# A change to a kernel

A Trainium2 kernel in raw Bass. Each change is traced through the code before it is run; then its result is given, and at the end why.

## The inputs

From the reference program:

~~~python
D_MODEL = 1024
BATCH = 1
SEQ = 1024
DEPTH = 1
DEC_BATCH = 8
DEC_SEQ = 4
PAST_LEN = 1024
PAGE_SIZE = 128
MLA_HEADS = 8
MLA_NOPE = 64
MLA_ROPE = 32
MLA_V = 64
MLA_Q_LORA = 256
MLA_KV_LORA = 128
MLA_SCALE = (MLA_NOPE + MLA_ROPE) ** -0.5
Q_BLOCK = 128
RET_HEADS = 4
RET_DK = 128
RET_DV = 128
RET_CHUNK = 128
N_EXPERTS = 64
N_GROUPS = 8
TOPK_GROUPS = 4
TOP_K = 6
EXPERT_FF = 256
SHARED_FF = 256
ROUTED_SCALE = 2.5
MOE_BLOCK = 128
ROPE_BASE = 10000.0
LN_EPS = 1e-5
RMS_EPS = 1e-6
DEEPNORM_ALPHA = (2 * DEPTH) ** 0.25
DEEPNORM_BETA = (8 * DEPTH) ** -0.25
IN_SPLITS = (MLA_Q_LORA, MLA_KV_LORA, MLA_ROPE, RET_HEADS * RET_DK, RET_HEADS * RET_DK,
             RET_HEADS * RET_DV, RET_HEADS * RET_DV, D_MODEL, D_MODEL)
IN_WIDTH = sum(IN_SPLITS)
kernel_name = 'hybrid_mla_retention_moe_deepnorm_step'
~~~

The reference program's inputs, by name, type and shape:

~~~text
x_prompt: float32 [1, 1024, 1024]
x_sample: float32 [8, 4, 1024]
cache_ckv: float32 [80, 128, 128]
cache_krope: float32 [80, 128, 32]
state_ret: float32 [8, 4, 128, 128]
page_table: int32 [8, 8]
w_in: float32 [1024, 4512]
q_norm_g: float32 [256]
w_q_up: float32 [256, 768]
kv_norm_g: float32 [128]
w_uk: float32 [128, 512]
w_uv: float32 [128, 512]
ret_gn_g: float32 [512]
w_mla_o: float32 [512, 1024]
w_ret_o: float32 [512, 1024]
w_out: float32 [1024, 1024]
ln1_g: float32 [1024]
ln1_b: float32 [1024]
w_router: float32 [1024, 64]
router_bias: float32 [64]
w_exp_gate: float32 [64, 1024, 256]
w_exp_up: float32 [64, 1024, 256]
w_exp_down: float32 [64, 256, 1024]
w_sh_gate: float32 [1024, 256]
w_sh_up: float32 [1024, 256]
w_sh_down: float32 [256, 1024]
ln2_g: float32 [1024]
ln2_b: float32 [1024]
~~~

## The kernel

This version passes the check below. Parts that the changes do not touch are left out, as marked.

~~~python
from contextlib import ExitStack
import concourse.bass as bass
from concourse import mybir
ALU = mybir.AluOpType
ACT = mybir.ActivationFunctionType
F32 = mybir.dt.float32
F32R = mybir.dt.float32r
I32 = mybir.dt.int32
U32 = mybir.dt.uint32
AX = mybir.AxisListType
P = 128
D = 1024
KD = D // P
NT = 9
# ... lines 15 to 19 left out
XT = 1056
TC = XT // 3
QL, KVL, ROPE, NOPE, VD, HEADS = 256, 128, 32, 64, 64, 8
HALF = ROPE // 2
S = 1024
DB, DQ = 8, 4
N_PHYS = 80
PAST = 1024
NE, TOPK, FF = 64, 6, 256
LIST = (NE + 1) * TOK
OVER = 52
BK_STEPS = 34
ALPHA = 2.0 ** 0.25
# ... lines 33 to 36 left out
NS = DB * DQ
# ... lines 38 to 42 left out
def project(nc, passed, x_hi, x_lo, gw_sb, gw_in, gates, rot, rot_in, a_rot, ident, id_in, a_ident, xT, w_in, w_gate, proj):
    with ExitStack() as ctx:
# ... lines 45 to 59 left out
        ps = ctx.enter_context(nc.psum_tensor("ps", [P, 4, 512], F32))
# ... lines 61 to 254 left out
def attention(nc, passed, mixT, oT, pages, early, ident, ckv, krp, nxt, a, proj, retT, gateT):
    with ExitStack() as ctx:
        sb = lambda n, s, d=F32: ctx.enter_context(nc.sbuf_tensor("t_" + n, s, d))
        sem = lambda n: nc.alloc_semaphore("t_" + n)
# ... lines 259 to 283 left out
        turned = sb("turned", [P, 16, 512])
        turned_flat = turned[:].rearrange("p a b -> p (a b)")
        cq = turned_flat[:, 0:NT * QL].rearrange("p (t c) -> p t c", t=NT)
        rt = turned_flat[:, NT * (QL + KVL):NT * (QL + KVL) + 4 * TC].rearrange("p (a s c) -> p a s c", a=2, s=2)
# ... lines 288 to 326 left out
        after = lambda m: first[m] + n_groups(m)
# ... lines 328 to 425 left out
        def _(dve):
# ... lines 427 to 439 left out
            for c in range(3):
                at = slice(c * TC, (c + 1) * TC)
                for r in range(2):
# ... lines 443 to 450 left out
                    for j in range(4):
                        part = slice(32 * j, 32 * j + 32)
# ... lines 453 to 526 left out
        def _(act):
# ... lines 528 to 559 left out
            def expo(m):
# ... lines 561 to 569 left out
                for r, h in enumerate(heads):
                    at = slice(512 * r, 512 * r + (i + 1) * P)
                    ins = s_.activation(prob[:, m % 2, at], slot(m, S)[:, at], ACT.Exp, bias=nmax[:, m % 2, r:r + 1], accum_out=sums[:, h, i:i + 1])
# ... lines 573 to 744 left out
def retention(nc, passed, x_hi, x_lo, gw_sb, gw_in, first, rot, rot_in, ident, id_in, ckv, krp, a, proj, retT, gateT, out_ret_p, out_ret_s, out_ckv_p, out_ckv_s, out_kr_p, out_kr_s):
    with ExitStack() as ctx:
# ... lines 747 to 788 left out
        ps = [ctx.enter_context(nc.psum_tensor(f"r_ps{i}", [P, 512], F32)) for i in range(6)] + gate_ps
# ... lines 790 to 803 left out
        def _(sp):
# ... lines 805 to 830 left out
            for h in range(HR):
# ... lines 832 to 850 left out
                if h == 2:
                    sp.wait_ge(ckv_ok, 1)
                    sp.dma_start(out_ckv_p.rearrange("(t p) c -> p t c", p=P), ckv[:, 0:8, :]).then_inc(lat_out, 16)
                    sp.dma_start(out_ckv_s, ckv[0:NS, 8, :]).then_inc(lat_out, 16)
                    sp.wait_ge(kr_ok, 2)
                    sp.dma_start(out_kr_p.rearrange("(t p) c -> p t c", p=P), krp[:, 0:8, NOPE:]).then_inc(lat_out, 16)
                    sp.dma_start(out_kr_s, krp[0:NS, 8, NOPE:]).then_inc(lat_out, 16)
# ... lines 858 to 869 left out
        def _(pool):
# ... lines 871 to 879 left out
            for h in range(HR):
# ... lines 881 to 885 left out
                pool.wait_ge(turned, 6 * h)
# ... lines 887 to 897 left out
                g.tensor_tensor(kds[:], kr[0:NS, 8:9, :].broadcast_to([NS, DB, P]), cols[0:NS, 1:1 + DB].unsqueeze(2).broadcast_to([NS, DB, P]), ALU.mult).then_inc(k_dec, 1)
# ... lines 899 to 904 left out
        def _(dve):
# ... lines 906 to 911 left out
            def rotate(h):
# ... lines 913 to 920 left out
                dve.wait_ge(turned, 6 * h)
# ... lines 922 to 927 left out
            def swish(h):
                for c in range(3):
# ... lines 930 to 932 left out
                    v.tensor_tensor(srg[:, h % 2, at], srg[:, h % 2, at], ps[6 + u % 2][:, 0:TC], ALU.mult).then_inc(srg_ok, 1)
# ... lines 934 to 967 left out
            for h in range(HR):
# ... lines 969 to 985 left out
                v.tensor_tensor(qd_own, qT[:, S:S + NS].rearrange("p (b q) -> p b q", b=DB), qdec[:, S:S + NS].rearrange("p (b q) -> p b q", b=DB), ALU.mult).then_inc(qs_ok, 1)
# ... lines 987 to 990 left out
                v.tensor_tensor(attT_s[:], ps[4][0:NS, 0:NS], dmask_s[:], ALU.mult).then_inc(att_ok, 1)
                dve.wait_ge(state_out, h * 32)
                for n in range(8):
# ... lines 994 to 1001 left out
                    if n == 3:
                        for g in range(2):
                            dve.wait_ge(kv_mm, h * 4 + 2 + g)
                            ins = v.scalar_tensor_tensor(st_out[:, 4 * g:4 * g + 4, :].rearrange("p b n -> p (b n)"), st_in[:, 4 * g:4 * g + 4, :].rearrange("p b n -> p (b n)"), cols[:, 10:11], ps[g][:], ALU.mult, ALU.add)
                        ins.then_inc(sto_ok, 1)
                        split(CH * h + 3)
                split(CH * h + 4)
                for n in range(NT):
# ... lines 1010 to 1017 left out
                    else:
                        dve.wait_ge(os_mm, h + 1)
                        v.bn_stats(bst[0:NS, n, :], ps[4][0:NS, P:2 * P]).then_inc(dv, 1)
# ... lines 1021 to 1031 left out
        def _(act):
            s_ = nc.scalar
            def rounded(n):
                if n < NCH:
                    act.wait_ge(gw_in[n % 2], 16 * (n // 2) + 16)
                    act.wait_ge(g_mm, 3 * max(n - 1, 0))
                    s_.copy(gw_hi[:, n % 2], gw_sb[:, n % 2]).then_inc(gw_rounded, 1)
            def unit(h, u):
# ... lines 1040 to 1043 left out
                if i == 0:
                    if c == 0 and h >= 2:
                        act.wait_ge(r_ev, 3 * (h - 1))
                    s_.activation(srg[:, h % 2, at], bank, ACT.Sigmoid).then_inc(sig_ok, 1)
# ... lines 1048 to 1051 left out
                s_.activation(g_out[:, m % 2, at], bank, ACT.Sigmoid).then_inc(g_ev, 1)
# ... lines 1053 to 1055 left out
            for h in range(HR):
# ... lines 1057 to 1062 left out
                for g in range(6):
                    dst, part = (qT, kT)[g // 3], g % 3
                    w = 512 if part < 2 else P
                    act.wait_ge(turned, h * 6 + g + 1)
                    s_.copy(dst[:, part * 512:part * 512 + w], ps[g % 2][:, 0:w]).then_inc(ev, 1)
# ... lines 1068 to 1090 left out
        def _(pe):
# ... lines 1092 to 1118 left out
            for h in range(HR):
# ... lines 1120 to 1124 left out
                for g in range(6):
                    src, part = (qr, kr)[g // 3], g % 3
# ... lines 1127 to 1136 left out
                    mm.then_inc(turned, 1)
# ... lines 1138 to 1155 left out
                t_.matmul(ps[4][0:NS, 0:NS], kT[:, S:S + NS], qT[:, S:S + NS], start=True, stop=True).then_inc(att_mm, 1)
# ... lines 1157 to 1187 left out
def mixing(nc, passed, mixT, oT, pages, nxt, wo, wo1_in, a, gateT, h_rows, base, tok_list):
    with ExitStack() as ctx:
# ... lines 1190 to 1195 left out
        rT_hi = sb("rT_hi", [P, 4, XT], F32R)
        rT_lo = sb("rT_lo", [P, 4, XT], F32R)
        r_raw, w_raw, sg0, r_in, w_in_s, sg0_in = nxt
        w_hi = sb("w_hi", [P, 2, 8, P], F32R)
        w_lo = sb("w_lo", [P, 2, 8, P], F32R)
        sg = (sg0, sb("sg1", [P, 2, XT]))
        t1 = pages[:, 5632 + 2 * XT:5632 + 2 * XT + 2 * TC].rearrange("p (u n) -> p u n", u=2)
        t2 = pages[:, 4224:4224 + 2 * TC].rearrange("p (u n) -> p u n", u=2)
# ... lines 1204 to 1212 left out
        def _(sp):
# ... lines 1214 to 1222 left out
            sp.dma_start(pages[:, 0:KD * 512].rearrange("p (k n) -> p k n", k=KD), a["w_out"].rearrange("(k p) n -> p k n", p=P)[:, :, 512:D]).then_inc(wo1_in, 16)
            for j in range(2, KD):
                sp.wait_ge(w_hi_ok, 2 * j - 2)
                sp.wait_ge(w_lo_ok, 2 * j - 2)
                sp.dma_start(w_raw[:, j % 2], a["w_mix"][j]).then_inc(w_in_s[j % 2], 16)
# ... lines 1228 to 1231 left out
        def _(pool):
            pool.dma_start(tok_list, a["list_fill"]).then_inc(filled, 16)
            for x in (h_rows, base):
                pool.dma_start(x[XT:TOK, :], a["zero_rows"][0:TOK - XT, :]).then_inc(filled, 16)
# ... lines 1236 to 1238 left out
        def _(act):
            s_ = nc.scalar
            def weights(j, q):
                act.wait_ge(w_in_s[j % 2], 16 * (j // 2) + 16)
                act.wait_ge(b_done, 3 * max(j - 1, 0))
                s_.copy(w_hi[:, j % 2, 4 * q:4 * q + 4], w_raw[:, j % 2, 4 * q:4 * q + 4]).then_inc(w_hi_ok, 1)
            weights(0, 0)
            for k in range(4):
                s_.copy(oT_hi[:, k], oT[:, k]).then_inc(o_hi_ok, 1)
            weights(0, 1)
            act.wait_ge(r_in, 64)
            for k in range(4):
                s_.copy(rT_hi[:, k], r_raw[:, k]).then_inc(r_hi_ok, 1)
# ... lines 1252 to 1256 left out
            for k in range(KD):
                s_.copy(wo_hi[:, k], wo_raw[:, k]).then_inc(wo_hi_ok, 1)
# ... lines 1259 to 1262 left out
        def _(dve):
            v = nc.vector
            def weights(j, q):
                at = slice(4 * q, 4 * q + 4)
# ... lines 1267 to 1271 left out
            def unit(j, c):
                u = 3 * j + c
                at = slice(c * TC, (c + 1) * TC)
# ... lines 1275 to 1278 left out
                v.tensor_tensor(t1[:, u % 2], sg[j % 2][:, 0, at], A[u % 3][:, 0:TC], ALU.mult).then_inc(ta_ok, 1)
                dve.wait_ge(b_done, u + 1)
                v.tensor_tensor(t2[:, u % 2], sg[j % 2][:, 1, at], B[u % 3][:, 0:TC], ALU.mult).then_inc(tb_ok, 1)
# ... lines 1282 to 1308 left out
        def _(pe):
            t_ = nc.tensor
            def part(out, w0, hi, lo, j, c):
                at = slice(c * TC, (c + 1) * TC)
                for k in range(4):
                    for s, (w, x) in enumerate(((w_hi, hi), (w_hi, lo), (w_lo, hi))):
                        mm = t_.matmul(out[:, 0:TC], w[:, j % 2, w0 + k, :], x[:, k, at], start=k == 0 and s == 0, stop=k == 3 and s == 2)
                return mm
            def a_part(j, c):
# ... lines 1318 to 1322 left out
                part(A[u % 3], 0, oT_hi, oT_lo, j, c).then_inc(a_done, 1)
            def b_part(j, c):
# ... lines 1325 to 1329 left out
                part(B[u % 3], 4, rT_hi, rT_lo, j, c).then_inc(b_done, 1)
            def first_part(out, w0, hi, lo, hi_ok, lo_ok, done):
                pe.wait_ge(w_lo_ok, w0 // 4 + 1)
                for k in range(4):
                    pe.wait_ge(hi_ok, k + 1)
                    pe.wait_ge(lo_ok, k + 1)
                    for c in range(3):
                        at = slice(c * TC, (c + 1) * TC)
                        for s, (w, x) in enumerate(((w_hi, hi), (w_hi, lo), (w_lo, hi))):
                            mm = t_.matmul(out[c][:, 0:TC], w[:, 0, w0 + k, :], x[:, k, at], start=k == 0 and s == 0, stop=k == 3 and s == 2)
# ... lines 1340 to 1347 left out
def trunk(nc, passed, begun, mixT, ident, early, wo_parts, m_parts, wb, gu_in, ready, pages, wo1_in, w_d, d_in, a, h_rows, base, tok_list, meta):
    with ExitStack() as ctx:
        sb = lambda n, s, d=F32: ctx.enter_context(nc.sbuf_tensor("m_" + n, s, d))
        sem = lambda n: nc.alloc_semaphore("m_" + n)
        G = 3
        xg, lst, list_u, list_w, g_idx, x_in_e, lists_ok, g_ok, hb_out, z_out = ready
        m_hi, m_lo, z, hb = m_parts
        wo_hi, wo_lo, wo1_hi, wo1_lo = wo_parts
        w_gu = pages[:, 0:KD * 512].rearrange("p (k n) -> p k n", k=KD)
# ... lines 1357 to 1364 stand in the diff
        mhalf = sb("mhalf", [P, 1])
        bias = sb("bias", [P, NE])
        tri = sb("tri", [P, P])
        ones = sb("ones", [P, P])
        iota = sb("iota", [P, NE + 1])
        ebase = sb("ebase", [P, NE])
# ... lines 1371 to 1397 left out
        eqk = sb("eqk", [P, NE])
        bt = sb("bt", [P, 8])
        meta_i = sb("meta_i", [P, 2], I32)
        nblk_i = sb("nblk_i", [P, 1], I32)
        Y, xT, x_turned, xT_act, xT_dve, e_gu_done = begun
        T = ctx.enter_context(nc.psum_tensor("m_T", [P, 2, 512], F32))
# ... lines 1404 to 1413 stand in the diff
        hb_in = [sem(f"hb_in{s}") for s in range(3)]
        block = ctx.enter_context(nc.Block())
        NCONST = 11
        CHOOSE, PLACE = 22, 7
# ... lines 1418 to 1423 stand in the diff
            return slice(t * P, t * P + n_of(t))
        @block.sync
        def _(sp):
            def x_rows(t):
                sp.dma_start(z[0:n_of(t), t % 3, :], a["x"][tok(t), :]).then_inc(x_in_s[t % 3], 16)
            x_rows(0)
# ... lines 1430 to 1436 left out
            sp.dma_start(w_r[:], a["w_router"].rearrange("(k p) n -> p k n", p=P)).then_inc(w_in_s, 16)
            sp.dma_start(w_sd, a["w_sh_down"].rearrange("(k p) n -> p k n", p=P)).then_inc(w_in_s, 16)
            sp.wait_ge(wo1_hi_ok, KD)
            sp.wait_ge(wo1_lo_ok, KD)
            sp.dma_start(w_gu[:, :, 0:256], a["w_sh_gate"].rearrange("(k p) n -> p k n", p=P)).then_inc(w_in_s, 16)
            sp.dma_start(w_gu[:, :, 256:512], a["w_sh_up"].rearrange("(k p) n -> p k n", p=P)).then_inc(w_in_s, 16)
            for t in range(NT):
                sp.wait_ge(h_ok, t + 1)
                sp.dma_start(h_rows[tok(t), :], z[0:n_of(t), t % 3, :]).then_inc(h_out_s[t % 3], 16)
                if t + 3 < NT:
                    sp.wait_ge(turned, 2 * t + 2)
                    sp.wait_ge(h_out_s[t % 3], 16 * (t // 3) + 16)
                    x_rows(t + 3)
            def h_again(t):
                sp.wait_ge(h_out_s[t % 3], 16 * (t // 3) + 16)
                sp.dma_start(hb[0:n_of(t), t % 3, :], h_rows[tok(t), :]).then_inc(hb_in[t % 3], 16)
            for t in range(3):
                h_again(t)
            for n, t in enumerate(ORDER):
                sp.wait_ge(base_ok, n + 1)
                sp.dma_start(base[tok(t), :], again(t)[0:n_of(t), t % 3, :]).then_inc(hb_out[t % 3] if t < 6 else z_out, 16)
# ... lines 1458 to 1461 left out
        def _(pool):
# ... lines 1463 to 1472 left out
            for t in range(NT):
                if t % G == 0:
                    pool.wait_ge(slot_ok, t // G + 1)
                for k in range(TOPK):
                    g.indirect_dma_start(tok_list, bass.IndirectOffsetOnAxis(ap=slot_c[:, t, k:k + 1], axis=0), entry[:, t, k, :], None).then_inc(listed, 16)
            pool.wait_ge(listed, 16 * TOPK * NT)
            pool.dma_start(lst[:].rearrange("e t two -> e (t two)"), tok_list.rearrange("(e t) two -> e (t two)", t=TOK)[0:NE, 0:2 * P]).then_inc(lst_in, 16)
# ... lines 1480 to 1486 left out
        def _(act):
            s_ = nc.scalar
            def rounded(t):
                n = n_of(t)
                act.wait_ge(y_done, max(t - 1, 0))
                s_.copy(m_hi[:, t % 2, :, 0:n], mixT[:, :, tok(t)]).then_inc(m_hi_ok, 1)
            def evac(t):
                n = n_of(t)
                act.wait_ge(m_lo_ok, t + 1)
                for q in range(2):
                    act.wait_ge(turned, 2 * t + q + 1)
                    s_.copy(hT[:, 4 * q:4 * q + 4, tok(t)], T[:, q, :].rearrange("p (k n) -> p k n", k=4)[:, :, 0:n]).then_inc(hT_ok, 1)
            def scores(t):
                n = n_of(t)
                act.wait_ge(r_done, t + 1)
# ... lines 1502 to 1511 stand in the diff
            for k in range(KD):
                s_.copy(wo1_hi[:, k], w_gu[:, k]).then_inc(wo1_hi_ok, 1)
            for t in range(NT):
                if t >= 3:
                    scores(t - 3)
                if t + 2 < NT:
# ... lines 1518 to 1520 left out
            act.wait_ge(y_done, NT)
            for s in range(4):
                act.dma_start(wb[s][:].rearrange("p q k n -> p (q k n)"), a["w_exp_gu"][s]).then_inc(gu_in[s], 16)
            evac(NT - 2)
            scores(NT - 3)
            scores(NT - 2)
# ... lines 1527 to 1534 stand in the diff
            act.wait_ge(x_turned, 1)
            s_.copy(xT[:, 0, 0:4, :].rearrange("p k n -> p (k n)"), Y[1][:, 0, :]).then_inc(xT_act, 1)
            act.wait_ge(meta_out, 32)
        @block.vector
        def _(dve):
            v = nc.vector
            def residue(t):
                n = n_of(t)
                dve.wait_ge(m_hi_ok, t + 1)
                v.tensor_tensor(m_lo[:, t % 2, :, 0:n], mixT[:, :, tok(t)], m_hi[:, t % 2, :, 0:n].bitcast(F32), ALU.subtract).then_inc(m_lo_ok, 1)
            def statistics(t):
# ... lines 1546 to 1548 left out
                v.scalar_tensor_tensor(z[0:n, s, :], z[0:n, s, :], ALPHA, Y[t % 2][0:n].rearrange("p a b -> p (a b)"), ALU.mult, ALU.add).then_inc(z_ok, 1)
                dve.wait_ge(z_ok, t + 1)
                v.bn_stats(bst[0:n, t, 0:6], z[0:n, s, 0:512]).then_inc(st, 1)
                v.bn_stats(bst[0:n, t, 6:12], z[0:n, s, 512:D]).then_inc(st, 1)
                dve.wait_ge(st, 3 * t + 2)
                v.bn_aggr(mv[0:n, t, :], bst[0:n, t, :]).then_inc(st, 1)
                dve.wait_ge(st, 3 * t + 3)
                v.tensor_scalar(col[0:n, t, 0:1], mv[0:n, t, 1:2], LN_EPS, None, ALU.add).then_inc(var_ok, 1)
            def normalised(t):
                n, zt = n_of(t), z[0:n_of(t), t % 3, :]
                v.scalar_tensor_tensor(zt, zt, mv[0:n, t, 0:1], g1[0:n], ALU.subtract, ALU.mult).then_inc(scaled, 1)
# ... lines 1560 to 1566 stand in the diff
                    ins.then_inc(rt, 1)
                    dve.wait_ge(rt, n[0])
                T0 = G * b
                scb = sc[:, T0:T0 + G, :]
                dve.wait_ge(sc_ok, T0 + G)
                link(v.tensor_tensor(sel[:], scb, bias[:].unsqueeze(1).broadcast_to([P, G, NE]), ALU.add))
                for t in range(G):
                    for q in range(8):
                        ins = v.max(top2[:, t, q, :], sel[:, t, 8 * q:8 * q + 8])
                link(ins)
                link(v.tensor_tensor(gs[:], top2[:, :, :, 0], top2[:, :, :, 1], ALU.add))
                for t in range(G):
                    ins = v.max(m8[:, t, :], gs[:, t, :])
                link(ins)
                for t in range(G):
                    ins = v.max_index(i8[:, t, :], m8[:, t, :], gs[:, t, :])
                link(ins)
                link(v.tensor_copy(f4[:], i8[:, :, 0:4]))
# ... lines 1585 to 1590 stand in the diff
                link(v.tensor_scalar(gm[:], gm[:], 1.0, 1e30, ALU.subtract, ALU.mult))
                link(v.tensor_tensor(sel4, sel4, gmb, ALU.add))
                for t in range(G):
                    ins = v.max(m8[:, t, :], sel[:, t, :])
                link(ins)
                for t in range(G):
                    ins = v.max_index(i8[:, t, :], m8[:, t, :], sel[:, t, :])
                link(ins)
# ... lines 1599 to 1604 stand in the diff
                link(v.tensor_tensor(cnt[:], cnt[:], valid[:, T0:T0 + G].unsqueeze(2).broadcast_to([P, G, NE]), ALU.mult))
                link(v.tensor_tensor(cum[:, 1, :], cum[:, 0, :], cnt[:, 0, :], ALU.add))
                link(v.tensor_tensor(cum[:, 2, :], cum[:, 1, :], cnt[:, 1, :], ALU.add))
                link(v.tensor_tensor(cum[:, 3, :], cum[:, 2, :], cnt[:, 2, :], ALU.add))
                for t in range(G):
                    at = slice(t * TOPK, (t + 1) * TOPK)
                    ins = v.tensor_tensor(prod[:, at, :], oh[:, at, :], sc[:, T0 + t, :].unsqueeze(1).broadcast_to([P, TOPK, NE]), ALU.mult)
                link(ins)
                link(v.tensor_reduce(w6[:].rearrange("p t k -> p (t k)"), prod[:], AX.X, ALU.add))
                assert n[0] == b * (CHOOSE + PLACE) + CHOOSE, n
            def place(b):
                n = [b * (CHOOSE + PLACE) + CHOOSE]
                def link(ins):
                    n[0] += 1
                    ins.then_inc(rt, 1)
                    dve.wait_ge(rt, n[0])
                T0 = G * b
                link(v.tensor_reduce(wsum[:, 0, :], w6[:], AX.X, ALU.add))
                link(v.reciprocal(wsum[:, 1, :], wsum[:, 0, :]))
                v.tensor_copy(entry[:, T0:T0 + G, :, 0], tid[:, T0:T0 + G].unsqueeze(2).broadcast_to([P, G, TOPK]))
                link(v.scalar_tensor_tensor(entry[:, T0:T0 + G, :, 1], w6[:], ROUTED_SCALE, wsum[:, 1, :].unsqueeze(2).broadcast_to([P, G, TOPK]), ALU.mult, ALU.mult))
                dve.wait_ge(rk_done, b + 1)
                link(v.tensor_tensor(rank[:], ebase[:].unsqueeze(1).broadcast_to([P, G, NE]), K[:, 0:G * NE].rearrange("p (t e) -> p t e", t=G), ALU.add))
                for t in range(G):
                    at = slice(t * TOPK, (t + 1) * TOPK)
                    ins = v.tensor_tensor(prod[:, at, :], oh[:, at, :], rank[:, t, :].unsqueeze(1).broadcast_to([P, TOPK, NE]), ALU.mult)
                link(ins)
                link(v.tensor_reduce(slot[:].rearrange("p t k -> p (t k)"), prod[:], AX.X, ALU.add))
                if b == NT // G - 1:
                    last = slot[:, G - 1, :]
                    v.scalar_tensor_tensor(last.unsqueeze(1), last.unsqueeze(1), valid[:, NT - 1:NT], dump[:, NT - 1, :].unsqueeze(1), ALU.mult, ALU.add).then_inc(rt_alone, 1)
                    dve.wait_ge(rt_alone, 1)
# ... lines 1637 to 1648 stand in the diff
                dve.wait_ge(d_done, i + 1)
                if t < 6:
                    dve.wait_ge(hb_in[s], 16 * (t // 3) + 16)
# ... lines 1652 to 1662 stand in the diff
            def counted():
                dve.wait_ge(tot_done, 1)
                v.tensor_scalar(total[:], K[:, 256:256 + NE], -1.0, 0.0, ALU.add, ALU.max).then_inc(bk, 1)
            def overflow():
                n = [1]
                dve.wait_ge(bk, 1)
                def link(ins):
                    n[0] += 1
                    ins.then_inc(bk, 1)
                    dve.wait_ge(bk, n[0])
# ... lines 1673 to 1698 left out
                assert n[0] == BK_STEPS, n
            residue(0)
            residue(1)
            for k in range(KD):
                dve.wait_ge(wo1_hi_ok, k + 1)
                v.tensor_tensor(wo1_lo[:, k], w_gu[:, k], wo1_hi[:, k].bitcast(F32), ALU.subtract).then_inc(wo1_lo_ok, 1)
            dve.wait_ge(c_in, 16 * NCONST)
            dve.wait_ge(pl, 3)
            residue(2)
            for t in range(NT):
                statistics(t)
                normalised(t)
# ... lines 1711 to 1734 stand in the diff
        def _(pe):
            t_ = nc.tensor
            def out(t, c):
                n = n_of(t)
                if c == 0:
                    pe.wait_ge(m_lo_ok, t + 1)
                    if t >= 2:
                        pe.wait_ge(z_ok, t - 1)
                hi, lo = ((wo_hi, wo_lo), (wo1_hi, wo1_lo))[c]
                for k in range(KD):
                    if c and t == 0:
                        pe.wait_ge(wo1_lo_ok, k + 1)
                    for s, (m, w) in enumerate(((m_hi, hi), (m_hi, lo), (m_lo, hi))):
                        mm = t_.matmul(Y[t % 2][0:n, c, :], m[:, t % 2, k, 0:n], w[:, k, :], start=k == 0 and s == 0, stop=k == KD - 1 and s == 2)
                if c:
                    mm.then_inc(y_done, 1)
            def turn(t):
                n = n_of(t)
                pe.wait_ge(h_ok, t + 1)
                pe.wait_ge(hT_ok, 2 * t)
                for q in range(2):
                    for k in range(4):
                        d = (4 * q + k) * P
                        mm = t_.transpose(T[:, q, k * P:k * P + n], z[0:n, t % 3, d:d + P], ident[0:n, 0:n])
                    mm.then_inc(turned, 1)
            def router(t):
                n = n_of(t)
                pe.wait_ge(hT_ok, 2 * t + 2)
                if t == 0:
                    pe.wait_ge(w_in_s, 64)
                pe.wait_ge(sc_ok, t)
                for k in range(KD):
                    mm = t_.matmul(R[0:n, (t % 8) * NE:(t % 8 + 1) * NE], hT[:, k, tok(t)], w_r[:, k, :], start=k == 0, stop=k == KD - 1)
                mm.then_inc(r_done, 1)
            def ranks(b):
                pe.wait_ge(rt, b * (CHOOSE + PLACE) + 20)
                if b == NT // G - 1:
# ... lines 1772 to 1799 stand in the diff
            out(0, 1)
            out(1, 1)
            pe.wait_ge(c_in, 16 * NCONST)
            for t in range(2, NT):
                out(t, 0)
                if t == 7:
                    ranks(0)
                if t >= 3:
# ... lines 1808 to 1837 stand in the diff
                mm.then_inc(x_turned, 1)
            pe.wait_ge(gu_in[0], 16)
            pe.wait_ge(xT_act, 1)
            for k in range(KD):
                if k == 4:
                    pe.wait_ge(xT_dve, 1)
                mm = t_.matmul(Y[0][:, 0, :], xT[:, 0, k, :], wb[0][:, :, k, :], start=k == 0, stop=k == KD - 1)
            mm.then_inc(e_gu_done, 1)
def experts(nc, passed, begun, acc_in, pages, ident, wb, gu_in, ready, w_d, d_in, early, ln2_in, a, h_rows, tok_list, meta, base):
    with ExitStack() as ctx:
# ... lines 1848 to 1850 left out
        xg, lst, list_u, list_w, g_idx, x_in, lists_ok, g_ok, hb_out, z_out = ready
        w_gu = wb
        GX, xT, x_turned, xT_act, xT_dve, gu_done = begun
        acc = pages[:].rearrange("p (t n) -> p t n", t=NT)
# ... lines 1855 to 1857 left out
        sig = sb("sig", [P, 2, FF])
        act_s = sb("act_s", [P, 2, FF])
        aT = sb("aT", [P, 2, 2, P])
        y_sb = sb("y_sb", [P, 2, D])
        T = [GX[1][:, i, :] for i in range(2)]
        G = [GX[0][:, i, :] for i in range(2)]
        A = ctx.enter_context(nc.psum_tensor("e_A", [P, 512], F32))
        Y = [ctx.enter_context(nc.psum_tensor(f"e_Y{i}", [P, 512], F32)) for i in range(2)]
        (over_in, over_ok, over_clear, s_ok, y_out, sig_ok, a1_ok,
         act_ok, a_turned, aT_ok, d_done, y_act, y_dve) = [sem(n) for n in
            "over_in over_ok over_clear s_ok y_out sig_ok a1_ok "
            "act_ok a_turned aT_ok d_done y_act y_dve".split()]
# ... lines 1870 to 1882 left out
        def _(sp):
            def gate_up(e, s):
                one = slice(e, e + 1) if isinstance(e, int) else bass.ds(e, 1)
                sp.dma_start(w_gu[s][:].rearrange("p q k n -> p (q k n)"), a["w_exp_gu"][one].rearrange("a p n -> p (a n)")).then_inc(gu_in[s], 16)
            def down(e, s):
                one = slice(e, e + 1) if isinstance(e, int) else bass.ds(e, 1)
                sp.dma_start(w_d[:, s].rearrange("p k n -> p (k n)"), a["w_exp_dn"][one].rearrange("a p n -> p (a n)")).then_inc(d_in[s], 16)
            for s in range(W):
                down(s, s)
# ... lines 1892 to 1895 left out
            with sp.Fori(0, more) as r:
                for s in range(W):
                    first = number(sp, sp.snap(r * W + s), 1, LIST - P)
                    sp.dma_start(over[:, bass.ds(sp.snap(r * W + s), 1), :].rearrange("p o two -> p (o two)"),
# ... lines 1900 to 1902 left out
            def refill(r, s, e):
                free = sp.snap(r * W + (s - W + 1))
                wait_alone(sp, gu_done, free)
                gate_up(e, s)
                wait_alone(sp, d_done, free)
                down(e, s)
# ... lines 1909 to 1950 left out
        def _(act):
            s_ = nc.scalar
            def gate(n, c):
                act.wait_ge(gu_done, n)
                s_.activation(sig[:, c, :], G[c][:, 0:FF], ACT.Sigmoid).then_inc(sig_ok, 1)
            def turned_act(n, c):
                act.wait_ge(a_turned, n)
                s_.copy(aT[:, c].rearrange("p k n -> p (k n)"), A[:, 0:2 * P]).then_inc(aT_ok, 1)
            def turned(n, c):
                act.wait_ge(x_turned, n)
                s_.copy(xT[:, c, 0:4, :].rearrange("p k n -> p (k n)"), T[0]).then_inc(xT_act, 1)
            def weigh(n, c, s, stored):
                act.wait_ge(d_done, n)
# ... lines 1964 to 1966 left out
                s_.activation(y_sb[:, c, 0:512], Y[0][:], ACT.Copy, scale=w_col[:, s:s + 1]).then_inc(y_act, 1)
            for s in range(W):
                if s >= 1:
                    gate(s, (s - 1) % 2)
                if s >= 2:
                    turned_act(s - 1, s % 2)
                if s >= 1:
                    turned(2 * s + 1, s % 2)
# ... lines 1975 to 1977 left out
            with act.Fori(1, more + NE // W) as r:
                for s in range(W):
                    c = s % 2
                    gate(at(act, r, W, s), 1 - c)
                    turned_act(at(act, r, W, s - 1), c)
                    turned(at(act, r, 2 * W, 2 * s + 1), c)
                    weigh(at(act, r, W, s - 1), c, (s - 2) % W, at(act, r, 16 * W, 16 * (s - 3)))
            r = act.snap(more + NE // W)
            gate(at(act, r, W, 0), 1)
            turned_act(at(act, r, W, -1), 0)
            weigh(at(act, r, W, -1), 0, 2, at(act, r, 16 * W, -48))
            turned_act(at(act, r, W, 0), 1)
            weigh(at(act, r, W, 0), 1, 3, at(act, r, 16 * W, -32))
        @block.vector
        def _(dve):
            v = nc.vector
            def take(j, s, n_in=None):
                if n_in is not None:
                    dve.wait_ge(x_in[s], n_in)
                v.tensor_copy(g_idx[s][:], col(list_u, j)).then_inc(g_ok, 1)
            def take_out(j, s):
                v.tensor_copy(s_idx[s][:], col(list_u, j)).then_inc(s_ok, 1)
                v.tensor_copy(w_col[:, s:s + 1], col(list_w, j)).then_inc(s_ok, 1)
            def gated(n, c):
                dve.wait_ge(sig_ok, n)
                v.tensor_tensor(sig[:, c, :], sig[:, c, :], G[c][:, 0:FF], ALU.mult).then_inc(a1_ok, 1)
                dve.wait_ge(a1_ok, n)
                v.tensor_tensor(act_s[:, c, :].rearrange("p (k q) -> p q k", k=2), sig[:, c, :].rearrange("p (q k) -> p q k", k=2),
                                G[c][:, FF:2 * FF].rearrange("p (q k) -> p q k", k=2), ALU.mult).then_inc(act_ok, 1)
            def turned(n, c):
                dve.wait_ge(x_turned, n)
                v.tensor_copy(xT[:, c, 4:8, :].rearrange("p k n -> p (k n)"), T[1]).then_inc(xT_dve, 1)
            def weigh(n, c, s):
                dve.wait_ge(d_done, n)
                dve.wait_ge(s_ok, at(dve, n, 2, 0))
                v.tensor_scalar(y_sb[:, c, 512:D], Y[1][:], w_col[:, s:s + 1], None, ALU.mult).then_inc(y_dve, 1)
# ... lines 2014 to 2023 left out
            v.tensor_copy(list_u[:, NE:], over[:, :, 0]).then_inc(lists_ok, 1)
            v.tensor_copy(list_w[:, NE:], over[:, :, 1]).then_inc(lists_ok, 1)
            dve.wait_ge(lists_ok, 4)
# ... lines 2027 to 2048 left out
        def _(pe):
# ... lines 2050 to 2057 left out
            def down(n, c, s, n_in, n_free):
                pe.wait_ge(d_in[s], n_in)
                pe.wait_ge(aT_ok, n)
                pe.wait_ge(y_act, n_free)
                pe.wait_ge(y_dve, n_free)
                for q in range(2):
                    for k in range(2):
                        mm = t_.matmul(Y[q][:], aT[:, c, k, :], w_d[:, s, k, q * 512:(q + 1) * 512], start=k == 0, stop=k == 1)
                mm.then_inc(d_done, 1)
            def gate_up(n, c, s, n_in):
                pe.wait_ge(gu_in[s], n_in)
                pe.wait_ge(xT_act, n)
                for k in range(KD):
                    if k == 4:
                        pe.wait_ge(xT_dve, n)
                    mm = t_.matmul(G[c], xT[:, c, k, :], w_gu[s][:, :, k, :], start=k == 0, stop=k == KD - 1)
                mm.then_inc(gu_done, 1)
            def turn_act(n, c, n_free):
                pe.wait_ge(act_ok, n)
                pe.wait_ge(aT_ok, n_free)
                for k in range(2):
                    mm = t_.transpose(A[:, k * P:(k + 1) * P], act_s[:, c, k * P:(k + 1) * P], ident[:])
                mm.then_inc(a_turned, 1)
# ... lines 2081 to 2101 left out
def finish(nc, pages, acc_in, early, ln2_in, out_p, out_s):
    with ExitStack() as ctx:
# ... lines 2104 to 2148 left out
        def _(dve):
# ... lines 2150 to 2156 left out
            def scaled(t):
# ... lines 2158 to 2171 left out
def program(nc, a, o):
# ... lines 2173 to 2181 left out
    with nc.semaphore("passed") as passed, ExitStack() as whole:
        gw_in, gu_in, x_in, hb_out, d_in, w_mix_in = [[whole.enter_context(nc.semaphore(f"{n}{s}")) for s in range(c)] for n, c in
                                      (("gw_in", 2), ("gu_in", 4), ("x_in_e", 4), ("hb_out", 3), ("d_in", 4), ("w_mix_in", 2))]
        acc_in = [whole.enter_context(nc.semaphore(f"acc_in{t}")) for t in range(NT)]
        id_in, lists_ok, g_ok, z_out, gw_rounded, gw_split, g_mm, rot_in, r_in, sg0_in, wo1_in, ln2_in, x_turned, xT_act, xT_dve, gu_done = [whole.enter_context(nc.semaphore(n)) for n in "id_in lists_ok g_ok z_out gw_rounded gw_split g_mm rot_in r_in sg0_in wo1_in ln2_in x_turned xT_act xT_dve e_gu_done".split()]
        ident = whole.enter_context(nc.sbuf_tensor("ident", [P, P], F32))
# ... lines 2188 to 2190 left out
        with (nc.sbuf_tensor("x_hi", [P, KD, XT], F32R) as x_hi, nc.sbuf_tensor("x_lo", [P, KD, XT], F32R) as x_lo,
              nc.sbuf_tensor("gw_sb", [P, 2, KD, P], F32) as gw_sb, nc.sbuf_tensor("gw_hi", [P, 2, KD, P], F32R) as gw_hi,
              nc.sbuf_tensor("gw_lo", [P, 2, KD, P], F32R) as gw_lo, nc.sbuf_tensor("rot", [P, 2, NT, 64], F32) as rot, nc.psum_tensor("gate_ps0", [P, 512], F32) as gate_ps0,
              nc.psum_tensor("gate_ps1", [P, 512], F32) as gate_ps1):
# ... lines 2195 to 2199 left out
        with nc.sbuf_tensor("mixT", [P, KD, XT], F32) as mixT, ExitStack() as ctx:
            oT = mixT[:, 4:8, :]
            pages = ctx.enter_context(nc.sbuf_tensor("pages", [P, 9216], F32))
# ... lines 2203 to 2223 left out
            lst = ctx.enter_context(nc.sbuf_tensor("lst", [NE, P, 2], F32))
            list_u = ctx.enter_context(nc.sbuf_tensor("list_u", [P, NE + OVER + 4], U32))
            list_w = ctx.enter_context(nc.sbuf_tensor("list_w", [P, NE + OVER + 4], F32))
            g_idx = [ctx.enter_context(nc.sbuf_tensor(f"g_idx{s}", [P, 1], U32)) for s in range(4)]
            ready = (xg, lst, list_u, list_w, g_idx, x_in, lists_ok, g_ok, hb_out, z_out)
            GX = [ctx.enter_context(nc.psum_tensor(n, [P, 2, 512], F32)) for n in ("e_G", "e_T")]
# ... lines 2230 to 2317 left out
~~~

## The check

Each version is built for the chip and then run in the instruction-level simulator with its race detector on. The run must end, and the outputs must be finite and agree with the reference within bounds. A version can fail by a data race, a semaphore race, a deadlock, NaN or inf, wrong values, a read of memory that it has not written, or a refusal by the build. The simulator fills memory that was never written with NaN and refuses most reads of bytes that still belong to an earlier tile.

## Change 1, to the kernel above

~~~diff
--- before.py
+++ after.py
@@ -1357,8 +1357,9 @@
         w_sd = pages[:, 4096:4096 + 2 * D].rearrange("p (k n) -> p k n", k=2)
         w_r = sb("w_r", [P, KD, NE])
         g1, b1 = early[:, 0:D], early[:, D:2 * D]
-        aT = pages[:, 6144:6144 + 2 * XT].rearrange("p (k n) -> p k n", k=2)
-        sgg = pages[:, 8256:8256 + 2 * TC].rearrange("p (k n) -> p k n", k=2)
+        aT = pages[:, 6144:6656].rearrange("p (c k n) -> p c k n", c=2, k=2)
+        sgg = pages[:, 6656:7168].rearrange("p (c n) -> p c n", c=2)
+        sact = pages[:, 7168:7680].rearrange("p (c n) -> p c n", c=2)
         bst = sb("bst", [P, NT, 12])
         mv = sb("mv", [P, NT, 2])
         col = sb("col", [P, NT, 3])
@@ -1404,10 +1405,10 @@
         RK = ctx.enter_context(nc.psum_tensor("m_RK", [P, 2, 512], F32))
         R, K = RK[:, 0, :], RK[:, 1, :]
         (w_in_s, c_in, x_in, pl, wo1_hi_ok, wo1_lo_ok, m_hi_ok, m_lo_ok, y_done, z_ok, st, var_ok, rstd_ok,
-         scaled, h_ok, h_out, turned, hT_ok, r_done, sc_ok, rt, rt_alone, rk_done, tot_done, slot_ok, listed, gu_done, sgg_ok, a1_ok, act_ok, d_done,
+         scaled, h_ok, h_out, turned, hT_ok, r_done, sc_ok, rt, rt_alone, rk_done, tot_done, slot_ok, listed, gu_done, sgg_ok, a1_ok, act_ok, a_turned, aT_ok, d_done,
          base_ok, base_out, bk, meta_out, lst_in, lists_T) = [sem(n) for n in (
             "w_in c_in x_in pl wo1_hi_ok wo1_lo_ok m_hi_ok m_lo_ok y_done z_ok st var_ok rstd_ok "
-            "scaled h_ok h_out turned hT_ok r_done sc_ok rt rt_alone rk_done tot_done slot_ok listed gu_done sgg_ok a1_ok act_ok d_done "
+            "scaled h_ok h_out turned hT_ok r_done sc_ok rt rt_alone rk_done tot_done slot_ok listed gu_done sgg_ok a1_ok act_ok a_turned aT_ok d_done "
             "base_ok base_out bk meta_out lst_in lists_T").split()]
         x_in_s = [sem(f"x_in{s}") for s in range(3)]
         h_out_s = [sem(f"h_out{s}") for s in range(3)]
@@ -1418,6 +1419,10 @@
         hT = mixT
         ORDER = (0, 1, 2, 6, 7, 8, 3, 4, 5)
         again = lambda t: hb if t < 6 else z
+        G_of = lambda i: Y[1][:, i % 2, :]
+        A_of = lambda i: R[:, 256 * (i % 2):256 * (i % 2) + 256]
+        D_of = lambda i: (T, Y[0])[i % 2]
+        STRIP, Q = 32, FF // 4
         def n_of(t):
             return P if t < NT - 1 else NS
         def tok(t):
@@ -1502,10 +1507,24 @@
                 if t == NT - 1:
                     act.wait_ge(pl, 3)
                 s_.activation(sc[0:n, t, :], R[0:n, (t % 8) * NE:(t % 8 + 1) * NE], ACT.Sigmoid).then_inc(sc_ok, 1)
-            def gate(c):
-                act.wait_ge(gu_done, c + 1)
-                act.wait_ge(a1_ok, c)
-                s_.activation(sgg, Y[0][:, :, 0:TC], ACT.Sigmoid).then_inc(sgg_ok, 1)
+            def gate(i):
+                t, c = ORDER[i], i % 2
+                act.wait_ge(gu_done, i + 1)
+                act.wait_ge(act_ok, max(i - 1, 0))
+                if t < NT - 1:
+                    s_.activation(sgg[:, c, :], G_of(i)[:, 0:FF], ACT.Sigmoid).then_inc(sgg_ok, 1)
+                else:
+                    s_.activation(sgg[:, c, 0:Q], G_of(i)[:, 0:Q], ACT.Sigmoid).then_inc(sgg_ok, 1)
+            def turned_act(i):
+                t, c = ORDER[i], i % 2
+                act.wait_ge(a_turned, i + 1)
+                act.wait_ge(d_done, max(i - 1, 0))
+                if t < NT - 1:
+                    s_.copy(aT[:, c].rearrange("p k n -> p (k n)"), A_of(i)).then_inc(aT_ok, 1)
+                else:
+                    four = A_of(i)[0:Q, 0:P].rearrange("p (k r n) -> p k r n", k=2, r=2)
+                    s_.copy(aT[0:Q, c, :, 0:NS], four[:, :, 0, :])
+                    s_.copy(aT[Q:2 * Q, c, :, 0:NS], four[:, :, 1, :]).then_inc(aT_ok, 1)
             rounded(0)
             rounded(1)
             act.wait_ge(wo1_in, 16)
@@ -1527,8 +1546,10 @@
             evac(NT - 1)
             gate(0)
             scores(NT - 1)
-            gate(1)
-            gate(2)
+            for i in range(1, NT):
+                turned_act(i - 1)
+                gate(i)
+            turned_act(NT - 1)
             act.wait_ge(bk, BK_STEPS)
             act.dma_start(meta[0:P, :], meta_i[:]).then_inc(meta_out, 16)
             act.dma_start(meta[P:P + 1, 0:1], nblk_i[0:1, :]).then_inc(meta_out, 16)
@@ -1560,7 +1581,7 @@
                 dve.wait_ge(scaled, t + 1)
                 dve.wait_ge(rstd_ok, t + 1)
                 v.scalar_tensor_tensor(zt, zt, col[0:n, t, 1:2], b1[0:n], ALU.mult, ALU.add).then_inc(h_ok, 1)
-            def choose(b):
+            def choose_groups(b):
                 n = [b * (CHOOSE + PLACE)]
                 def link(ins):
                     n[0] += 1
@@ -1585,6 +1606,13 @@
                 link(v.tensor_tensor(geq[:], iota[:, 0:8].unsqueeze(1).unsqueeze(3).broadcast_to([P, G, 8, 4]),
                                      f4[:].unsqueeze(2).broadcast_to([P, G, 8, 4]), ALU.is_equal))
                 link(v.tensor_reduce(gm[:], geq[:], AX.X, ALU.add))
+                assert n[0] == b * (CHOOSE + PLACE) + 8, n
+            def choose_experts(b):
+                n = [b * (CHOOSE + PLACE) + 8]
+                def link(ins):
+                    n[0] += 1
+                    ins.then_inc(rt, 1)
+                    dve.wait_ge(rt, n[0])
                 sel4 = sel[:].rearrange("p t (g k) -> p (t g) k", k=8)
                 gmb = gm[:].rearrange("p t g -> p (t g)").unsqueeze(2).broadcast_to([P, G * 8, 8])
                 link(v.tensor_tensor(sel4, sel4, gmb, ALU.mult))
@@ -1599,6 +1627,14 @@
                 link(v.tensor_copy(f6[:].rearrange("p (t k) -> p t k", k=TOPK), i8[:, :, 0:TOPK]))
                 link(v.tensor_tensor(oh[:], iota[:, 0:NE].unsqueeze(1).broadcast_to([P, G * TOPK, NE]),
                                      f6[:].unsqueeze(2).broadcast_to([P, G * TOPK, NE]), ALU.is_equal))
+                assert n[0] == b * (CHOOSE + PLACE) + 15, n
+            def count(b):
+                n = [b * (CHOOSE + PLACE) + 15]
+                def link(ins):
+                    n[0] += 1
+                    ins.then_inc(rt, 1)
+                    dve.wait_ge(rt, n[0])
+                T0 = G * b
                 link(v.tensor_reduce(cnt[:], oh[:].rearrange("p (t k) e -> p t e k", k=TOPK), AX.X, ALU.add))
                 if b:
                     v.tensor_copy(cum[:, 0, :], cum[:, G, :])
@@ -1637,12 +1673,14 @@
                 link(v.tensor_copy(slot_c[:, T0:T0 + G, :], slot[:]))
                 dve.sem_inc(slot_ok, 1)
                 assert n[0] == (b + 1) * (CHOOSE + PLACE), n
-            def swished(c):
-                at = slice(c * TC, (c + 1) * TC)
-                dve.wait_ge(sgg_ok, c + 1)
-                v.tensor_tensor(sgg, sgg, Y[0][:, :, 0:TC], ALU.mult).then_inc(a1_ok, 1)
-                dve.wait_ge(a1_ok, c + 1)
-                v.tensor_tensor(aT[:, :, at], sgg, Y[1][:, :, 0:TC], ALU.mult).then_inc(act_ok, 1)
+            def swished(i):
+                t, c, g = ORDER[i], i % 2, G_of(i)
+                w = FF if t < NT - 1 else Q
+                dve.wait_ge(sgg_ok, i + 1)
+                v.tensor_tensor(sgg[:, c, 0:w], sgg[:, c, 0:w], g[:, 0:w], ALU.mult).then_inc(a1_ok, 1)
+                dve.wait_ge(a1_ok, i + 1)
+                dve.wait_ge(a_turned, max(i - 1, 0))
+                v.tensor_tensor(sact[:, c, 0:w], sgg[:, c, 0:w], g[:, w:2 * w], ALU.mult).then_inc(act_ok, 1)
             def shared(i):
                 t = ORDER[i]
                 n, s, x = n_of(t), t % 3, again(t)
@@ -1652,11 +1690,11 @@
                 else:
                     dve.wait_ge(h_out_s[s], 48)
                     dve.wait_ge(turned, 2 * NT)
-                v.scalar_tensor_tensor(x[0:n, s, :], x[0:n, s, :], ALPHA, (T, RK)[i % 2][0:n].rearrange("p a b -> p (a b)"), ALU.mult, ALU.add).then_inc(base_ok, 1)
+                v.scalar_tensor_tensor(x[0:n, s, :], x[0:n, s, :], ALPHA, D_of(i)[0:n].rearrange("p a b -> p (a b)"), ALU.mult, ALU.add).then_inc(base_ok, 1)
             def first_lists():
                 dve.wait_ge(lists_T, 2)
-                v.tensor_copy(list_u[:, 0:NE], Y[1][:, 0, 0:NE]).then_inc(lists_ok, 1)
-                v.tensor_copy(list_w[:, 0:NE], Y[1][:, 1, 0:NE]).then_inc(lists_ok, 1)
+                v.tensor_copy(list_u[:, 0:NE], K[:, 0:NE]).then_inc(lists_ok, 1)
+                v.tensor_copy(list_w[:, 0:NE], K[:, NE:2 * NE]).then_inc(lists_ok, 1)
                 dve.wait_ge(lists_ok, 2)
                 for s in range(3):
                     v.tensor_copy(g_idx[s][:], list_u[:, s:s + 1]).then_inc(g_ok, 1)
@@ -1711,24 +1749,41 @@
                 if 3 <= t + 2 < NT:
                     residue(t + 2)
                 if t == 5:
-                    choose(0)
+                    choose_groups(0)
+                    choose_experts(0)
+                if t == 6:
+                    count(0)
                 if t == 7:
                     place(0)
-            choose(1)
+            choose_groups(1)
             swished(0)
+            choose_experts(1)
+            count(1)
+            swished(1)
+            choose_groups(2)
+            shared(0)
             place(1)
-            choose(2)
-            swished(1)
+            swished(2)
+            choose_experts(2)
+            shared(1)
+            count(2)
+            swished(3)
             place(2)
             counted()
-            shared(0)
-            shared(1)
+            shared(2)
+            swished(4)
+            shared(3)
+            swished(5)
+            shared(4)
+            swished(6)
+            shared(5)
             overflow()
-            swished(2)
-            for i in range(2, NT):
-                shared(i)
-                if i == 5:
-                    first_lists()
+            swished(7)
+            shared(6)
+            swished(8)
+            first_lists()
+            shared(7)
+            shared(8)
             dve.wait_ge(x_turned, 2)
             v.tensor_copy(xT[:, 0, 4:8, :].rearrange("p k n -> p (k n)"), Y[1][:, 1, :]).then_inc(xT_dve, 1)
         @block.tensor
@@ -1772,28 +1827,50 @@
                     t_.matmul(K[:, 256:256 + NE], ones[:], cum[:, G, :], start=True, stop=True).then_inc(tot_done, 1)
                 t_.matmul(K[:, 0:G * NE], tri[:], cnt[:].rearrange("p t e -> p (t e)"), start=True, stop=False)
                 t_.matmul(K[:, 0:G * NE], ones[:], cum[:, 0:G, :].rearrange("p t e -> p (t e)"), start=False, stop=True).then_inc(rk_done, 1)
-            def gate_up(c, units):
-                if c:
-                    pe.wait_ge(act_ok, c)
-                for i in units:
-                    if c == 0 and i % 2 == 0:
-                        pe.wait_ge(z_ok, NT - 1 if i else NT)
-                    for k in range(KD):
-                        mm = t_.matmul(Y[i // 2][:, i % 2, 0:TC], w_gu[:, k, i * P:(i + 1) * P], hT[:, k, c * TC:(c + 1) * TC], start=k == 0, stop=k == KD - 1)
-                if units[-1] == 1:
+            def gate_up(i, ks):
+                t = ORDER[i]
+                if ks[0] == 0:
+                    if i < 2:
+                        pe.wait_ge(z_ok, NT - 1)
+                    else:
+                        pe.wait_ge(act_ok, i - 1)
+                    if i == 0:
+                        pe.wait_ge(w_in_s, 64)
+                for k in ks:
+                    if t < NT - 1:
+                        mm = t_.matmul(G_of(i), hT[:, k, tok(t)], w_gu[:, k, :], start=k == 0, stop=k == KD - 1)
+                    else:
+                        for j in range(4):
+                            part = w_gu[:, k, :].rearrange("p (two n) -> p two n", two=2)[:, :, j * Q:(j + 1) * Q]
+                            mm = t_.matmul(G_of(i)[STRIP * j:STRIP * j + NS, 0:2 * Q], hT[:, k, tok(t)], part, start=k == 0, stop=k == KD - 1)
+                if ks[-1] == KD - 1:
                     mm.then_inc(gu_done, 1)
+            def turn_act(i):
+                t, c = ORDER[i], i % 2
+                pe.wait_ge(act_ok, i + 1)
+                if i:
+                    pe.wait_ge(aT_ok, i)
+                else:
+                    pe.wait_ge(sc_ok, NT)
+                if t < NT - 1:
+                    for k in range(2):
+                        mm = t_.transpose(A_of(i)[:, k * P:(k + 1) * P], sact[:, c, k * P:(k + 1) * P], ident[:])
+                else:
+                    mm = t_.transpose(A_of(i)[0:Q, 0:P], sact[:, c, 0:Q], ident[:])
+                mm.then_inc(a_turned, 1)
             def down(i):
                 t = ORDER[i]
                 n = n_of(t)
-                pe.wait_ge(base_ok, max(i - 1, 0))
-                if i == 0:
+                pe.wait_ge(aT_ok, i + 1)
+                if i >= 2:
+                    pe.wait_ge(base_ok, i - 1)
+                elif i == 1:
+                    pe.wait_ge(z_ok, NT)
+                else:
                     pe.wait_ge(hT_ok, 2 * NT)
-                if i == 1:
-                    pe.wait_ge(sc_ok, NT)
-                    pe.wait_ge(bk, 1)
                 for c in range(2):
                     for k in range(2):
-                        mm = t_.matmul((T, RK)[i % 2][0:n, c, :], aT[:, k, tok(t)], w_sd[:, k, c * 512:(c + 1) * 512], start=k == 0, stop=k == 1)
+                        mm = t_.matmul(D_of(i)[0:n, c, :], aT[:, i % 2, k, 0:n], w_sd[:, k, c * 512:(c + 1) * 512], start=k == 0, stop=k == 1)
                 mm.then_inc(d_done, 1)
             out(0, 0)
             out(1, 0)
@@ -1808,30 +1885,32 @@
                     router(t - 3)
                 out(t, 1)
                 turn(t - 2)
+            FIRST, SECOND = range(0, 4), range(4, KD)
             router(NT - 3)
             turn(NT - 2)
-            gate_up(0, (2, 3))
+            gate_up(0, FIRST)
             router(NT - 2)
             turn(NT - 1)
-            gate_up(0, (0, 1))
-            ranks(1)
+            gate_up(0, SECOND)
             router(NT - 1)
-            gate_up(1, (2, 3, 0, 1))
-            ranks(2)
-            pe.wait_ge(act_ok, 2)
-            down(0)
-            down(1)
-            gate_up(2, (2, 3, 0, 1))
-            down(2)
-            pe.wait_ge(act_ok, 3)
-            for i in range(3, NT):
-                down(i)
-                if i == 5:
+            for i in range(1, NT):
+                gate_up(i, FIRST)
+                turn_act(i - 1)
+                if i == 4:
+                    ranks(2)
+                gate_up(i, SECOND)
+                if i == NT - 1:
                     pe.wait_ge(lst_in, 16)
+                    pe.wait_ge(bk, 1)
                     for q in range(2):
-                        t_.transpose(Y[1][:, q, 0:NE], lst[:, :, q], ident[0:NE, 0:NE]).then_inc(lists_T, 1)
-            pe.wait_ge(lists_ok, 2)
+                        t_.transpose(K[:, q * NE:(q + 1) * NE], lst[:, :, q], ident[0:NE, 0:NE]).then_inc(lists_T, 1)
+                down(i - 1)
+                if i == 1:
+                    ranks(1)
+            turn_act(NT - 1)
+            down(NT - 1)
             pe.wait_ge(x_in_e[0], 16)
+            pe.wait_ge(base_ok, NT - 1)
             for q in range(2):
                 for k in range(4):
                     mm = t_.transpose(Y[1][:, q, k * P:(k + 1) * P], xg[0][:, (4 * q + k) * P:(4 * q + k + 1) * P], ident[:])
~~~

### Trace

1. The hunks in order.
   - Views: `aT`, `sgg` and the new `sact` lie in `pages` columns 6144:6656, 6656:7168 and 7168:7680.
   - Semaphores: `a_turned` and `aT_ok` are added.
   - Helpers: `G_of` (banks of `Y[1]`), `A_of` (halves of the bank `R`), `D_of` (`T` or `Y[0]`), and `STRIP, Q = 32, 64`.
   - ACT: `gate(i)` and `turned_act(i)` run per token tile, in a loop over nine tiles.
   - DVE: `choose` is split into `choose_groups`, `choose_experts` and `count`, each with its own start value for `rt`. `swished`, `shared` and `first_lists` move to new PSUM sources. The DVE call order is rewritten.
   - PE: `gate_up(i, ks)`, `turn_act`, `down` and the final loop are new, and `ranks` and the list transposes move.

2. Views. `w_gu` ends at 4096 and `w_sd` at 4096 + 2048 = 6144. The three new views end at 7680, and `pages` has 9216 columns. They do not overlap, and they lie inside the span that the old `aT` and `sgg` covered (6144 to 8960). This closes.

3. Is the feature layout of a full tile right? `matmul(G_of(i), hT[:, k, tok(t)], w_gu[:, k, :])` gives 128 tokens by 512 columns, one bank, with gate in 0:256 and up in 256:512. `swished` uses `w = FF`, so `g[:, w:2 * w]` is up. Two transposes put features 128k onward in `A_of(i)[:, k*P:...]`, and one copy fills `aT[:, c]`. It matches `w_sd[:, k, ...]`.

4. The 32-token tile is t = 8, at i = 5, c = 1. Strip j writes partitions 32j to 32j+31, columns 0:128, with gate features 64j..64j+63 first and up after. The Trainium skill (PSUM) states that `first_mm` clears a bank by the quadrants written, so the four strips may be open together. The transpose gives `A[q, 32j + n]`. With j = 2k + r, `four[:, :, 0, :]` goes to partitions 0:64 and `four[:, :, 1, :]` to 64:128, which is feature 128k + 64r + q. The layout is right.

5. Ring reuse.
   - `gate_up(i)` for i >= 2 waits `act_ok` >= i - 1, which means `swished(i - 2)` is done with the same `Y[1]` bank. For i = 0 and 1, `z_ok` >= 8 covers the last read of `Y[1]`, in `statistics(7)`.
   - `gate(i)` waits `act_ok` >= i - 1 before refilling `sgg[:, c]`.
   - `swished(i)` waits `a_turned` >= i - 1 before refilling `sact[:, c]`.
   - `turned_act(i)` waits `d_done` >= i - 1 before refilling `aT[:, c]`.
   - `turn_act(i)` waits `aT_ok` >= i, so PE never writes `R` while ACT reads it. For i = 0, `sc_ok` >= 9 covers the scores.
   - `down(i)` waits `base_ok` >= i - 1, with `z_ok` >= 9 for `Y[0]` and `hT_ok` >= 18 for `T`.

   All of these close.

6. Does the front of the schedule advance? PE runs `router(6)`, `turn(7)`, `gate_up(0, FIRST)`, `router(7)`, `turn(8)`, `gate_up(0, SECOND)`, `router(8)`. ACT runs `evac(7)`, `scores(6)`, `scores(7)`, `evac(8)`, `gate(0)`, `scores(8)`. `router(7)` needs `sc_ok` >= 7, from `scores(6)`. `turn(8)` needs `hT_ok` >= 16, from `evac(7)`. `router(8)` needs `sc_ok` >= 8, from `scores(7)`, which ACT runs before `evac(8)`. No cycle is here.

7. The split of `choose` and `rt`. The links are:
   - groups: sel, top2, gs, m8, i8, f4, geq, gm = 8;
   - experts: mult, gm, add, m8, i8, f6, oh = 7, reaching 15;
   - count: cnt, valid, three cum, prod, w6 = 7, reaching 22;
   - place: 7, by its kept assert, reaching 29.

   The asserts hold. They compare only the Python list `n`, restarted in each function, and say nothing about the true value of the semaphore.

8. Batch 0. At t = 5 the first two parts take `rt` from 0 to 15. At t = 6 `count(0)` takes it to 22. PE's `ranks(0)`, issued after `out(7, 0)`, waits for 20 and is met without needing `out(7, 1)`. At t = 7 `place(0)` waits `rk_done` >= 1 and takes `rt` to 29. This closes.

9. Batch 1. `choose_groups(1)` starts `n` at 29 and ends with `rt` = 37. `swished(0)` waits `sgg_ok` >= 1, which step 6 delivers, and does not touch `rt`. `choose_experts(1)` ends at 44 and `count(1)` at 51. `swished(1)` waits `sgg_ok` >= 2. PE runs `gate_up(1, FIRST)`, `turn_act(0)` on `act_ok` >= 1, and `gate_up(1, SECOND)`. ACT runs `turned_act(0)` and then `gate(1)`. So `swished(1)` completes.

10. Next in the DVE stream is `choose_groups(2)`, ahead of `shared(0)` and `place(1)`. Can its links be met? It sets `n = [b * (CHOOSE + PLACE)]` = 2 * 29 = 58. The first link makes `n[0]` 59, attaches `ins.then_inc(rt, 1)` and issues `dve.wait_ge(rt, n[0])`. The semaphore was 51 and becomes 52, while the wait asks for 59. The seven missing increments belong to `place(1)`, which comes later in the same DVE stream. The earlier order ran `place(1)` before `choose(2)`, so `rt` was 58 at this point.

11. Could another engine supply the seven? `place` closes its ops with its own `link`, on DVE, and PE's printed use of `rt` is `pe.wait_ge(rt, ...)`. `counted` and `overflow` use `bk`, and the lone step in `place` uses `rt_alone`. Exact `rt` waits such as the 20 of `ranks` leave no room for seven stray increments. DVE stops here.

12. What stops with it? PE passes `down(0)` on `aT_ok` >= 1 and reaches `ranks(1)`, whose wait for 49 is met by 51. It then goes on until it needs `act_ok` >= 3 in `turn_act(2)`, which `swished(2)` never gives. ACT and the DMA queues wait behind it, so the block never ends.

13. Remaining places, briefly. The data side of putting `choose_groups(2)` before `place(1)` is clean: it writes `sel`, `top2`, `gs`, `m8`, `i8`, `f4`, `geq` and `gm`, and `place(1)` reads `w6`, `oh`, `rank` and `slot`. The same count fault does not recur for `choose_experts(2)`, since `place(1)` precedes it, but its 66 is beyond the stall. `first_lists` reads `K` after `lists_T` >= 2, and PE's `bk` >= 1 wait protects the totals read by `counted`. Neither is reached.

14. Weighing. The certain fault on every schedule is the wait for `rt` >= 59 with the semaphore at 52, DVE waiting for its own later instructions. Nothing before that point shows a race, an illegal operand or an unwritten read. The forecast is a hang at the first link of `choose_groups(2)`.

Verdict before the run: it deadlocks (chance of passing: 3 in 100).

### Result

The version deadlocked.

~~~text
DeadlockException: Deadlock detected!
simulate(): machine quiescent with 17 timeline(s) still parked — deadlock:
  core 0 I-10090: parked on SemWait { wait: SyncWait { sync_type: semaphore, id: 197, ant_name: Some("m_act_ok"), wait_mode: sem_ge_imm, wait_value: Some(3), wait_reg: None }, receive_overhead_ns: 12 }
  core 0 I-8385: parked on SemWait { wait: SyncWait { sync_type: semaphore, id: 201, ant_name: Some("m_base_ok"), wait_mode: sem_ge_imm, wait_value: Some(1), wait_reg: None }, receive_overhead_ns: 0 }
  core 0 I-8493: parked on SemWait { wait: SyncWait { sync_type: semaphore, id: 192, ant_name: Some("m_slot_ok"), wait_mode: sem_ge_imm, wait_value: Some(2), wait_reg: None }, receive_overhead_ns: 8 }
  core 0 I-8733: parked on SemWait { wait: SyncWait { sync_type: semaphore, id: 198, ant_name: Some("m_a_turned"), wait_mode: sem_ge_imm, wait_value: Some(3), wait_reg: None }, receive_overhead_ns: 4 }
  core 0 I-9131: parked on SemWait { wait: SyncWait { sync_type: semaphore, id: 188, ant_name: Some("m_rt"), wait_mode: sem_ge_imm, wait_value: Some(59), wait_reg: None }, receive_overhead_ns: 7 }
[cut]
~~~

## Trying a fix

Steps 10 to 12 found this fault: `m_rt` is parked at 59, `m_act_ok` at 3, `m_a_turned` at 3. `m_base_ok` at 1 and `m_slot_ok` at 2 wait behind `shared(0)` and `place(1)`. The repair must run the seven links of `place(1)` before `choose_groups(2)`.

~~~diff
--- before.py
+++ after.py
@@ -1761,7 +1761,7 @@
             count(1)
             swished(1)
-            choose_groups(2)
             shared(0)
             place(1)
+            choose_groups(2)
             swished(2)
             choose_experts(2)
~~~

`rt` stands at 51 before `place(1)` and 58 after it, so `choose_groups(2)` starts at its own base and ends at 66. `place(1)` needs `ranks(1)`, which follows `down(0)` and waits for 49; `shared(0)` needs that same `down(0)`, so no cycle forms. `swished(2)` still precedes `shared(1)`. The risk is a fault hidden behind the stall, in the strips of tile 8 or the late lists; their waits appear to close. Chance of passing: 82 in 100.

The patched version passed the check.

The run confirms that the moved call ends the stall, and the patch cures the fault; the patched version was not run on a chip. "The repair must run the seven links of `place(1)` before `choose_groups(2)`" is too strong: giving the functions start values that follow the new order, with their asserts changed to match, should also serve (not run). The patch gives up the early place of `choose_groups(2)`, before `shared(0)`. The printed calls show no other place to mend.

## Why change 1 failed

The rule comes from the code: a position counted in Python must equal what has been added to the semaphore when the call runs. Before the change `place(1)` stood ahead of `choose(2)` in the DVE stream, which kept the two equal. A chip would hang too (not run), since the Trainium skill (Debugging Trainium Hangs) lists unsatisfiable semaphore waits as a cause of hangs.

The trace in hindsight. The forecast was right, and step 10 decided it. Step 12 also named PE's wait, `act_ok` >= 3, which the message prints. Step 11 rested on printed uses of `rt` while parts of the pool, DVE and other code are left out; the parked wait for 59 settles that nothing else supplied the increments. Its remark on "Exact `rt` waits" is no proof: they are `wait_ge`, which stray increments would satisfy early rather than block. The pass of the patched version settles the ring and layout doubts of steps 3 to 6 for the simulator only. Step 7's remark that the asserts compare only the Python list explains why the build accepted the order.

To carry over. When calls that each restart a hard-coded semaphore count are reordered within one engine's stream, add up the increments actually issued before each call and compare them with its start value, because asserts on the Python counter cannot see the order.
